# A change to a kernel

A Trainium2 kernel in raw Bass. Each change is traced through the code before it is run; then its result is given, and at the end why.

## The inputs

From the reference program:

~~~python
D_MODEL = 1024
BATCH = 1
SEQ = 256
DEPTH = 1
GLA_HEADS = 4
GLA_DK = D_MODEL // 16
GLA_DV = D_MODEL // 8
GLA_LOWRANK = 16
GLA_TAU = 16.0
GLA_CHUNK = 64
MOBA_HEADS = 4
MOBA_DH = 128
MOBA_BLOCK = 256
MOBA_TOPK = 3
MOBA_QCHUNK = 32
NUM_BUCKETS = 32
MAX_DISTANCE = 128
MAX_EXACT = NUM_BUCKETS // 2
D_FF = 2816
FFN_RES = 0.5
EPS = 1e-6
N_MOD = 9
GLA_QK_W = GLA_HEADS * GLA_DK
GLA_V_W = GLA_HEADS * GLA_DV
MOBA_W = MOBA_HEADS * MOBA_DH
IN_SIZES = (GLA_QK_W, GLA_QK_W, GLA_V_W, GLA_LOWRANK, GLA_V_W, MOBA_W, MOBA_W, MOBA_W, D_MODEL, D_MODEL)
IN_WIDTH = sum(IN_SIZES)
DEPTH_2 = 2
HEAD_DIM = 64
CONV_CH = 256
CONV_WIDTH = 3
HGRN_HEADS = 4
HGRN_DK = 64
HGRN_DV = 64
HGRN_QK = HGRN_HEADS * HGRN_DK
HGRN_WIDTH = HGRN_HEADS * HGRN_DV
CHUNK = 64
FOX_HEADS = 8
FOX_WIDTH = FOX_HEADS * HEAD_DIM
Q_BLOCK = 128
MIX_WIDTH = CONV_CH + HGRN_WIDTH + FOX_WIDTH
MIX_IN = sum(MIX_IN_SIZES)
MASK_VALUE = -1e30
_drawn_inputs = setup_inputs
def setup_inputs(seed=0):
    out = dict(first_inputs(seed))
    for name, value in second_inputs(seed + 1).items():
        if name != "x":
            out[name + "_2"] = value
    return out
def setup_inputs(seed=0):
    import zlib
    import numpy as np
    out = dict(_drawn_inputs(seed))
    spreads = {}
    factors = {'b_ada': 4.005,
     'norm_ff1': 4.383,
     'norm_mix': 2.799,
     'b_gla_lr': 5.848,
     'gla_norm': 6.442,
     'norm_ff2': 4.536,
     'ffn1_norm_2': 3.597,
     'hgrn_out_gain_2': 8.0,
     'fox_q_gain_2': 8.0,
     'fox_k_gain_2': 8.0,
     'ffn2_norm_2': 5.39}
    for name, (base, spread) in spreads.items():
        noise = np.random.default_rng([zlib.crc32(name.encode()), seed]).standard_normal(out[name].shape)
        drawn = base * np.exp(spread * noise) if base else spread * noise
        out[name] = __import__('jax').numpy.asarray(drawn.astype(out[name].dtype))
    for name, factor in factors.items():
        out[name] = (out[name] * factor).astype(out[name].dtype)
    return out
~~~

## The kernel

This version passes the check below. Parts that the changes do not touch are left out, as marked.

~~~python
from contextlib import ExitStack
import concourse.bass as bass
from concourse import mybir
import numpy as np
F32 = mybir.dt.float32
F32R = mybir.dt.float32r
U8 = mybir.dt.uint8
ALU = mybir.AluOpType
ACT = mybir.ActivationFunctionType
AX_X = mybir.AxisListType.X
P = 128
T = 256
TT = T // P
D = 1024
KD = D // P
F = 2816
KF = F // P
RING = 4
# ... lines 19 to 48 left out
def chunk_columns():
    cols, first = [], {}
    def add(name, counts):
        first[name] = len(cols)
        cols.extend(counts)
    def ffn(i):
        add(f"up{i}", [SLOT] * KF)
        add(f"down{i}", [KF // 2 * P] * (2 * KD))
    ffn(0)
    add("in0", [SLOT] * len(GLA_CHUNKS))
    add("branch", [KD * P] * KD)
    add("out0", [SLOT] * 4)
    ffn(1)
    for layer in (1, 2):
        ffn(2 * layer)
        add(f"in{layer}", [SLOT] * len(MIX_CHUNKS))
        add(f"out{layer}", [SLOT] * 4)
# ... lines 66 to 92 left out
C_IDENT, C_ANTI, C_HEAD, C_CAUSAL = 0, 128, 256, 384
# ... lines 94 to 118 left out
def build(nc, a, out):
    with ExitStack() as ctx:
        ctx.enter_context(nc.allow_non_contiguous_dma(reason="two vectors of a few elements"))
        def sb(name, shape, dt=F32):
            return ctx.enter_context(nc.sbuf_tensor(name, shape, dt))
        def sem(name):
            return ctx.enter_context(nc.semaphore(name))
# ... lines 126 to 142 left out
        sums, sq_pair = work[:, 0:2], work[:, 2:4]
# ... lines 144 to 151 left out
        ones = sb("ones", [P, P])
# ... lines 153 to 162 left out
        place_of_sq = ExitStack()
        negc_parts = place_of_sq.enter_context(nc.sbuf_tensor("negc_parts", [P, T], F32R))
        place_of_sq.close()
        sq = sb("sq", [P, T])
        stage = sq[:].rearrange("p (a c) -> p a c", a=2)
        rstd = sb("rstd", [P, T + TT])
        gain_f = sb("gain_f", [P, KD])
        wlr = sb("wlr", [P, KD, GLR_N])
        wlr_gain = sb("wlr_gain", [P, KD, GLR_N])
        ws = sb("ws", [P, 2, 2])
        wff = sb("wff", [P, 2, KD, FF_N])
        wgl = sb("wgl", [GLR_N, 256])
        rel = sb("rel", [NUM_BUCKETS, 4])
        fbias = sb("fbias", [8, 2])
        pick_parts = sb("pick_parts", [P, 8], F32R)
        ident_r = sb("ident_r", [P, P], F32R)
        causal_r = sb("causal_r", [P, P], F32R)
# ... lines 180 to 185 stand in the diff
        toe = sb("toe", [P, 4, T])
        toe_row = toe[0:4, 0:2].rearrange("p a t -> p (a t)")[:, 0:384]
        sumsq_f, sq_f = toe[:, 0:2], toe[:, 2:4]
        rstd_f = toe[:, 1]
        qk_sq = toe
        second = ExitStack()
        ada_second = second.enter_context(nc.sbuf_tensor("ada_second", [P, KD, 2, D // 2], F32))
        second.close()
        def ada_half(half_, k):
            if half_:
                return ada_second[:, k]
            at = (2, 3, RING + 2, RING + 3)[k // 2]
            return ada_first[:, at, k % 2 * D:(k % 2 + 1) * D].rearrange("p (a c) -> p a c", a=2)
        hidden = ExitStack()
        hhi = hidden.enter_context(nc.sbuf_tensor("hhi", [P, KF, T], F32R))
        hlo = hidden.enter_context(nc.sbuf_tensor("hlo", [P, KF, T], F32R))
        hidden.close()
        lv = sb("lv", [P, TT, 512])
        place_of_aq_ak = ExitStack()
        mix_hi = place_of_aq_ak.enter_context(nc.sbuf_tensor("mix_hi", [P, KD, T], F32R))
        place_of_aq_ak.close()
        aq = sb("aq", [P, 4, T])
        ak = sb("ak", [P, 4, T])
        av = sb("av", [P, TT, 512])
        gat = sb("gat", [P, 20, T])
        lq, lk = gat[:, 16:18], gat[:, 18:20]
        mask_in = gat[:, 16:20].rearrange("p a t -> p (a t)")
        early_sum = [toe[:].rearrange("p (a b) t -> p a (b t)", a=2), intra[:].rearrange("p (a b) c -> p a (b c)", a=2)]
# ... lines 214 to 219 stand in the diff
        prob_t = sb("prob_t", [P, 384])
        f_gate, f_log1p = [cross[0:8, 2 * i:2 * i + 2].rearrange("p a c -> p (a c)") for i in range(2)]
        negc = prob_t[0:8, 0:T]
        accs = ctx.enter_context(nc.psum_tensor("accs", [P, 1024], F32))
        psum = [ctx.enter_context(nc.psum_tensor(f"bank{i}", [P, 512], F32)) for i in range(2)]
        wide = ctx.enter_context(nc.psum_tensor("wide", [P, 1024], F32))
        ps_score = ctx.enter_context(nc.psum_tensor("ps_score", [P, 512], F32))
        ps_turn = ctx.enter_context(nc.psum_tensor("ps_turn", [P, 512], F32))
        acc = [accs[:, 0:512], accs[:, 512:1024]]
        ps_stat, ps_mod = psum
        def bank_pair(t):
            return (accs, wide)[t % 2][:].rearrange("p (a c) -> p a c", a=2)
        merged_hi = [hhi[:, (0, 2, 12, 14)[kk]:(0, 2, 12, 14)[kk] + 2] for kk in range(4)]
        merged_lo = [(hhi, hlo)[kk // 2][:, 16 + 2 * (kk % 2):18 + 2 * (kk % 2)] for kk in range(4)]
        ident = const[:, C_IDENT:C_IDENT + P]
        anti = const[:, C_ANTI:C_ANTI + P]
        same_head = const[:, C_HEAD:C_HEAD + P]
        causal = const[:, C_CAUSAL:C_CAUSAL + P]
        def pick(hd):
            return pick_parts[:, hd:hd + 1].to_broadcast([P, P])
        landed = [sem(f"landed{i}") for i in range(RING)]
        hi_ready = sem("hi_ready")
        lo_ready = sem("lo_ready")
        chunk_used = sem("chunk_used")
        evacuated = sem("evacuated")
        silu_ready = sem("silu_ready")
        hid_ready = sem("hid_ready")
        hhi_ready = sem("hhi_ready")
        hlo_ready = sem("hlo_ready")
        ada_landed = [sem(f"ada_landed{i}") for i in range(2)]
        early_landed = [sem(f"early_landed{i}") for i in range(2 * KD)]
        early_mod = sem("early_mod")
        early_step = sem("early_step")
# ... lines 253 to 258 stand in the diff
        consts = sem("consts")
        x_in = sem("x_in")
        set_up = sem("set_up")
        turned_a = sem("turned_a")
        vec_ready = sem("vec_ready")
        c_ready = sem("c_ready")
        x_turned = sem("x_turned")
        x_taken = sem("x_taken")
        mods = sem("mods")
        summed = sem("summed")
        squared, squared_f, pair_added, sum_clear = sem("squared"), sem("squared_f"), sem("pair_added"), sem("sum_clear")
        stat = sem("stat")
        rms = sem("rms")
        scaled = sem("scaled")
        ua_used = sem("ua_used")
        shift_parts = sem("shift_parts")
        wlr_scaled = sem("wlr_scaled")
        merged_ready = sem("merged_ready")
# ... lines 277 to 298 left out
        toe_psum, toe_sb, toe_out, toe_in = sem("toe_psum"), sem("toe_sb"), sem("toe_out"), sem("toe_in")
# ... lines 300 to 352 left out
        def tiles_of(tile, m, it=0, per=0):
# ... lines 354 to 356 left out
        def column(tile, m, it=0, per=0):
# ... lines 358 to 366 left out
        def out_bank(part, tt):
# ... lines 368 to 371 left out
            return ((ps_score, ps_turn), (ps_stat, ps_mod))[part - 1][tt]
        def score_bank(m, t):
            return ps_mod if m and t % 2 else ps_score
# ... lines 375 to 469 left out
        def _(pool):
            link = Chain(pool, pool_done)
            def ada_load(j, it=0):
                if j >= 2:
                    pool.wait_ge(ada_step, it * RING + j - 1)
# ... lines 475 to 498 left out
            def level_scale(m, l):
                s = LEVELS[l]
                dl, dr = halves(dec[:, l % 2], s)
                xl, xr = halves(xqk[:, l % 2], s)
# ... lines 503 to 508 left out
                nc.gpsimd.tensor_tensor(xr, halves(lq, s)[1], dr, ALU.mult).then_inc(xqk_ready, 1)
            def conv(m):
                x_, c_, b_, y, tmp = gat[:, 4:6], gat[:, 6:8], gat[:, 12:14], u[:, 0:2], gat[:, 10:12]
                pool.wait_ge(evacuated, 2 + UNIT[f"in{m}"] + [name for name, _, _ in MIX_CHUNKS].index("g12") + 1)
                link(nc.gpsimd.tensor_tensor(x_, x_, c_, ALU.mult))
                def tap(w, hp):
                    at = B_CONV + 6 * (m - 1) + 2 * w + hp
                    return vec_b[:, at:at + 1]
                for hp in range(2):
                    link(nc.gpsimd.tensor_scalar(y[:, hp], x_[:, hp], tap(2, hp), 1.0, ALU.mult, ALU.mult))
                for w, back in ((1, 1), (0, 2)):
                    for hp in range(2):
                        link(nc.gpsimd.tensor_scalar(tmp[:, hp], x_[:, hp], tap(w, hp), 1.0, ALU.mult, ALU.mult))
                    link(nc.gpsimd.tensor_tensor(y[:, :, back:T], y[:, :, back:T], tmp[:, :, 0:T - back], ALU.add))
                nc.gpsimd.tensor_tensor(y, y, b_, ALU.mult).then_inc(conv_ready, 1)
            def mixer(m):
                if m:
                    pool.wait_ge(evacuated, 2 + UNIT[f"up{2 * m}"] + 1)
# ... lines 527 to 533 stand in the diff
                        level_scale(m, l - 1)
                    if 0 <= l < len(LEVELS) - 1:
                        level_diffs(m, l)
                    if m == 0 and 1 <= s < 2 * KD - 1:
                        ada_load(5 * KD + 1 + s)
                if m:
                    conv(m)
            pool.dma_start(const[:], a["shape_constants"]).then_inc(consts, 16)
            pool.wait_ge(early_step, KD + 4)
            ada_load(0)
            ada_load(1)
            pool.dma_start(mask_in, a["level_masks"]).then_inc(masks_in, 16)
            ada_load(2)
            ada_load(3)
            with pool.Fori(0, 4, 2) as it:
                for t in range(KD):
                    ada_load(4 + t, it)
            for t in range(2 * KD, KF):
# ... lines 552 to 557 left out
        def _(act):
# ... lines 559 to 606 left out
            def ffn(i):
# ... lines 608 to 626 left out
                if i == 0:
                    act.wait_ge(toe_sb, 1)
                    act.dma_start(scratch[:], toe_row).then_inc(toe_out, 16)
# ... lines 630 to 685 left out
            def mixer(m):
                n0, e0 = seg(f"in{m}")
                steps = STEPS[m]
                z, t_, l_ = gat[:, 8:10], gat[:, 4:6], gat[:, 6:8]
                w = LIN_DV[m] * 4 // P
                lin = u[:, LIN_AT[m]:LIN_AT[m] + w]
                xs = xqk[:].rearrange("p a b t -> p (a b) t")[:, 0:w]
                ds = dec.rearrange("p a b t -> p (a b) t")[:, 0:w]
                for s in range(steps):
# ... lines 695 to 698 left out
                    if s == (LIN_FIRST[m] - 1 if m else 1):
# ... lines 700 to 705 left out
                        if m:
                            link(nc.scalar.activation(gat[:, 12:14], z, ACT.Exp, scale=-1.0))
# ... lines 708 to 711 left out
                        if m:
                            for hp in range(2):
                                j = 2 * (m - 1) + hp
                                ins = nc.scalar.activation(gat[:, 14 + hp], gat[:, 12 + hp], ACT.Ln, bias=1.0,
# ... lines 716 to 753 left out
                    if m == 0 and s == LIN_OUT[m] + 2:
                        nc.scalar.activation(ds, gat[:, 0:w], ACT.Silu).then_inc(gate_sig, 1)
# ... lines 756 to 758 left out
                if m == 0:
                    act.wait_ge(evacuated, 2 + e0 + steps)
                    nc.scalar.activation(gat[:, 4:20], gat[:, 4:20], ACT.Sigmoid).then_inc(gate_sig, 1)
                else:
                    act.wait_ge(evacuated, 2 + e0 + steps)
                    nc.scalar.activation(ds, gat[:, 0:w], ACT.Silu).then_inc(gate_sig, 1)
# ... lines 765 to 802 left out
            act.wait_ge(toe_out, 16)
            act.dma_start(toe[:], bass.AP(scratch, 0, [[1, P], [384, 4], [1, T]])).then_inc(toe_in, 16)
# ... lines 805 to 817 left out
        def _(dve):
# ... lines 819 to 854 left out
            def norm(name, tiles=range(KD)):
                g, b = norm_gain(name)
                q = SPLITS.index("in0u" if name == "in0" else name)
                def low_part(k):
                    dve.wait_ge(uhi_ready, KD * q + k + 1)
                    nc.vector.scalar_tensor_tensor(out=ulo[:, k], in0=u[:, k], scalar=b[:, k:k + 1],
                                                   in1=uhi[:, k].bitcast(F32), op0=ALU.add, op1=ALU.subtract
# ... lines 862 to 868 left out
            def clear_sums(name):
# ... lines 870 to 873 left out
                nc.vector.memset(sums, 0.0).then_inc(sum_clear, 1)
                dve.wait_ge(sum_clear, n + 1)
            def add_pair(name, count, p, it=0, signal=True):
# ... lines 877 to 880 left out
                ins = nc.vector.tensor_tensor(sums, sums, sq_pair, ALU.add)
                if name == "final":
                    dve.wait_ge(squared_f, it * 2 + count)
                    ins = nc.vector.tensor_tensor(sumsq_f, sumsq_f, sq_f, ALU.add)
# ... lines 885 to 888 left out
            def fold():
                return nc.vector.tensor_tensor(sumsq[:], sums[:, 0], sums[:, 1], ALU.add)
            def sums_done(name):
                if name == "final":
                    link(nc.vector.tensor_tensor(sumsq_f[:, 0], sumsq_f[:, 0], sumsq_f[:, 1], ALU.add))
# ... lines 894 to 899 left out
            def final_norms():
                dve.wait_ge(stat_f, 1)
                link(nc.vector.tensor_scalar(sq_f[:, 0], ps_stat[:, 0:T], EPS, EPS * EPS * D, ALU.mult, ALU.add))
                nc.vector.tensor_tensor(sumsq_f[:, 0], ps_stat[:, T:2 * T], sq_f[:, 0], ALU.add).then_inc(mean_f, 1)
# ... lines 904 to 908 left out
            def early_sum_step(half_, k):
# ... lines 910 to 913 left out
                else:
                    dve.wait_ge(early_step, half_ * KD + k - first)
                    ins = nc.vector.scalar_tensor_tensor(out=dst, in0=ada_half(half_, k), scalar=c_act[:, k:k + 1],
                                                         in1=dst, op0=ALU.mult, op1=ALU.add)
                ins.then_inc(early_step, 1)
            def early_take(half_):
                def four(tile, at):
                    return tile[:, at:at + 2 * KD].rearrange("p (a k) -> p a k", a=2)[:, :, 4 * half_:4 * half_ + 4]
                g = gain[:, 0, 4 * half_:4 * half_ + 4]
                dve.wait_ge(early_mod, half_ + 1)
                link(nc.vector.tensor_tensor(four(mod, 0), four((ps_mod, ps_turn)[half_], 0), four(vec_a, A_ADA), ALU.add))
                link(nc.vector.tensor_scalar(g, four(mod, 0)[:, 1], 1.0, None, ALU.add))
                ins = nc.vector.tensor_tensor(g, g, vec_a[:, A_FF1 + 4 * half_:A_FF1 + 4 * half_ + 4], ALU.mult)
                if half_:
                    ins.then_inc(mods, 1)
                    dve.wait_ge(mods, 1)
                else:
                    link(ins)
            def ada_sum(j, it=0):
                k, g = j % KD, j // KD
# ... lines 934 to 940 stand in the diff
                    dve.wait_ge(ada_step, it * RING + j)
# ... lines 942 to 947 stand in the diff
                    dst, bias = mod[:, lo:lo + KD], vec_a[:, A_ADA + lo:A_ADA + lo + KD]
                else:
                    dst = mod[:, bass.ds(it * RING + lo, KD)]
                    bias = vec_a[:, bass.ds(it * RING + A_ADA + lo, KD)]
                dve.wait_ge(mod_ready, it + 2 * (g + 3))
                nc.vector.tensor_tensor(dst, ps_mod[:, 0:KD], bias, ALU.add).then_inc(mod_taken, 1)
            def gain_make(j, at):
                link(nc.vector.tensor_scalar(gain[:, j], mod[:, (3 * j + 1) * KD:(3 * j + 2) * KD], 1.0, None, ALU.add))
                nc.vector.tensor_tensor(gain[:, j], gain[:, j], vec_a[:, at:at + 8], ALU.mult).then_inc(mods, 1)
            def ffn(i, first_scale=None):
                n0, e0 = seg(f"up{i}")
                def step(t, it=0):
                    g = it * RING + KF * i + t + 1
                    ps = acc[(e0 + t) % 2]
                    if i == 0:
                        dve.wait_ge(silu_ready, g)
                        nc.vector.tensor_tensor(hid[:, t % 2], silu[:, t % 2], ps[:, T:2 * T], ALU.mult
# ... lines 965 to 967 left out
                    else:
                        pair = gate_up[:, t % 2]
                        dve.wait_ge(chunk_used, it * RING + RING + n0 + t + 1)
                        if i == 1:
                            banks = bank_pair(t)
                            nc.vector.reduce_sum(ws[:, t % 2], banks[:, :, T:T + 2], AX_X)
# ... lines 974 to 982 left out
                        if i == 1:
                            ins = nc.vector.scalar_tensor_tensor(out=pair[:, 1], in0=pair[:, 1], scalar=ws[:, t % 2, 1:2],
                                                                 in1=pair[:, 0], op0=ALU.add, op1=ALU.mult)
                        else:
                            ins = nc.vector.tensor_tensor(pair[:, 1], pair[:, 0], pair[:, 1], ALU.mult)
                        ins.then_inc(hid_ready, 1)
                    dve.wait_ge(hhi_ready, g)
                    src = hid[:, t % 2] if i == 0 else gate_up[:, t % 2, 1]
                    nc.vector.tensor_tensor(tiles_of(hlo, t, it, RING), src, tiles_of(hhi, t, it, RING).bitcast(F32),
                                            ALU.subtract).then_inc(hlo_ready, 1)
                if i:
                    split_ahead(n0)
                    first_scale()
                    for t in range(RING):
                        step(t)
                    with dve.Fori(1, (KF - HI_LEAD) // RING) as it:
                        for t in range(RING):
                            step(t, it)
                    for t in range((KF - HI_LEAD) // RING * RING, KF):
                        step(t)
                else:
# ... lines 1004 to 1009 stand in the diff
                    for l in range(2):
                        g = vec_b[:, B_MIX + 8 * l:B_MIX + 8 * l + 8].unsqueeze(2).to_broadcast([P, KD, FF_N])
                        nc.vector.tensor_tensor(wff[:, l], wff[:, l], g, ALU.mult).then_inc(wff_ready, 1)
                    dve.wait_ge(mod_taken, 1)
                    link(nc.vector.tensor_scalar(half[:, 0:8], mod[:, 2 * KD:3 * KD], 0.5, None, ALU.mult))
                n0, e0 = seg(f"down{i}")
                g = residual_gate(i)
                after = next_gain(f"down{i}")
                name = {0: "in0", 1: "final", 2: "in1", 3: "up4", 4: "in2"}.get(i)
                if name:
                    clear_sums(name)
                def down(t, it=0):
                    if t % 2 == 0:
                        split_ahead(n0 + t, it)
                        if i == 0:
                            ada_sum(2 + KF + t, it)
                    else:
# ... lines 1027 to 1040 left out
                        nc.vector.scalar_tensor_tensor(out=hm, in0=acc[(e0 + m) % 2][:, 0:T], scalar=gm, in1=hm,
                                                       op0=ALU.mult, op1=ALU.add).then_inc(evacuated, 1)
# ... lines 1043 to 1059 left out
            def log_gates(m):
                z, l_, la, t_ = gat[:, 8:10], gat[:, 6:8], gat[:, 10:12], gat[:, 4:6]
                dve.wait_ge(l_ready, [1, 2, 4][m])
                link(nc.vector.scalar_tensor_tensor(out=la, in0=z, scalar=0.0, in1=l_, op0=ALU.min, op1=ALU.subtract))
                if m:
                    dve.wait_ge(l_ready, 2 * m + 1)
                    link(nc.vector.tensor_tensor(la, la, gat[:, 14:16], ALU.add))
                for hp in range(2):
                    for tt in range(TT):
                        v = la[:, hp, tt * P:(tt + 1) * P]
                        ins = nc.vector.tensor_tensor_scan(bcum[:, hp, tt * P:(tt + 1) * P], v, v, 0.0, ALU.add, ALU.bypass)
                ins.then_inc(bcum_ready, 1)
                if m:
                    nc.vector.scalar_tensor_tensor(out=t_, in0=z, scalar=0.0, in1=l_, op0=ALU.max, op1=ALU.add
# ... lines 1074 to 1080 left out
            def forget_gates(m):
# ... lines 1082 to 1085 left out
                link(nc.vector.tensor_tensor_scan(negc, f_gate, f_gate, 0.0, ALU.add, ALU.bypass))
# ... lines 1087 to 1106 left out
            def softmax(m, t):
# ... lines 1108 to 1111 left out
                nc.vector.reduce_max(st[:, 0:1], ps[:, 0:P], AX_X)
                link(nc.vector.reduce_max(st[:, 1:2], ps[:, P:3 * P], AX_X))
# ... lines 1114 to 1145 left out
            def take(m, s):
# ... lines 1147 to 1161 left out
                else:
                    c = int(name[1:])
                    dst = gat[:, c:c + 2]
                if name == "g12" and m == 0:
                    v.wait_ge(mod_ready, 2 * (GROUPS + 2))
                if m == 0 and s < 2:
                    banks = bank_pair(s)
                    ins = v.reduce_sum(ws[:, s], banks[:, :, T:T + 2], AX_X)
# ... lines 1170 to 1206 left out
            def mixer(m):
# ... lines 1208 to 1210 left out
                xs = xqk[:].rearrange("p a b t -> p (a b) t")[:, 0:w]
                ds = dec.rearrange("p a b t -> p (a b) t")[:, 0:w]
                for s in range(STEPS[m]):
                    if m and s == 0:
                        split_lo(n0 + LO_LEAD)
                        scale_of(f"in{m}")
                        take(m, 0)
                        dve.wait_ge(f_ready, m)
                        link(nc.vector.tensor_tensor(f_gate, ps_score[0:8, 0:T], rstd[0:8, 0:T], ALU.mult))
                        nc.vector.tensor_scalar(f_gate, f_gate, fbias[:, m - 1:m], None, ALU.add
                                                ).then_inc(f_taken, 1)
                        continue
                    if m == 0 and s == 0:
                        split_lo(n0 + LO_LEAD)
                        root("in0")
                        take(0, 0)
                        dve.wait_ge(pe_glr, 1)
                        nc.vector.tensor_copy(ws_glr, ps_turn[0:GLR_N, T:T + 1])
                        link(nc.vector.tensor_tensor(glr, ps_turn[0:GLR_N, 0:T], rstd[0:GLR_N, 0:T], ALU.mult))
                        nc.vector.tensor_scalar(glr, glr, ws_glr, None, ALU.add).then_inc(dve_glr, 1)
                        norm("in0", range(4))
                        dve.wait_ge(pe_z, 1)
                        for hp in range(2):
                            ins = nc.vector.tensor_scalar(gat[:, 8 + hp], ps_score[:, hp * T:(hp + 1) * T],
# ... lines 1235 to 1240 stand in the diff
                        log_gates(m)
                    if m and s in (Q_AT, K_AT):
                        dve.wait_ge(evacuated, 2 + e0 + s)
                        qk_square(m, aq if s == Q_AT else ak)
                    if m and s in (Q_AT + 1, K_AT + 1):
                        qk_norm(m, s == K_AT + 1)
                    for side in range(2):
                        att_phase(m, att_slot(m, s, side))
                        if m == 0 and s == 2 and side == 0:
                            log_gates(m)
                        if side == 0:
                            split_lo_half(n0 + s + LO_LEAD, 0)
                        if m and side == 0 and s == LIN_FIRST[m]:
                            keys(m)
                        if side == 0 and s == LIN_OUT[m] + (m == 0):
                            dve.wait_ge(lin_ready, m + 1)
                            nc.vector.tensor_copy(lin, wide[:, 0:w * T].rearrange("p (k t) -> p k t", t=T)
                                                  ).then_inc(lin_taken, 1)
                    if m and s == STEPS[m] - 1:
                        split_mixed_lo(m, PAIRS[m][:3])
                    take(m, s)
                    l = s - LIN_FIRST[m] - 1
                    if 0 <= l < len(LEVELS):
                        level_take(m, l)
                    split_lo_half(n0 + s + LO_LEAD, 1)
                    if m and s == LIN_FIRST[m]:
# ... lines 1267 to 1272 stand in the diff
                        split_mixed_lo(m, range(4))
                if m:
                    split_ahead(FIRST[f"out{m}"])
                    lin_gate(m, lin, xs, ds)
                    split_mixed_lo(m, PAIRS[m][3:])
                if m == 0:
                    n0, e0 = seg("branch")
                    dve.wait_ge(gate_sig, 2)
                    for t in range(KD):
                        split_ahead(n0 + t)
                        if t in (3, 5, 7):
                            split_merged(t // 2 - 1)
                        ps = acc[(e0 + t) % 2]
                        dve.wait_ge(chunk_used, RING + n0 + t + 1)
                        nc.vector.tensor_tensor(u[:, t], ps[:, 0:T], gat[:, 4 + t], ALU.mult)
                        ins = nc.vector.tensor_tensor(silu[:, t % 2], ps[:, T:2 * T], gat[:, 12 + t], ALU.mult)
                        ins.then_inc(evacuated, 1)
                        dve.wait_ge(evacuated, 2 + e0 + t + 1)
                        ins = nc.vector.tensor_tensor(u[:, t], u[:, t], silu[:, t % 2], ALU.add)
# ... lines 1292 to 1295 left out
                if m == 0:
                    group_take(GROUPS - 1)
# ... lines 1298 to 1307 left out
                for t in range(4):
                    dve.wait_ge(chunk_used, RING + n0 + t + 1)
                    ps = acc[(e0 + t) % 2]
                    if m == 0:
                        for j in range(2):
                            g = mod[:, 5 * KD + 2 * t + j:5 * KD + 2 * t + j + 1]
                            ins = nc.vector.scalar_tensor_tensor(out=h[:, 2 * t + j], in0=ps[:, j * T:(j + 1) * T],
                                                                 scalar=g, in1=h[:, 2 * t + j],
                                                                 op0=ALU.mult, op1=ALU.add)
                    else:
                        ins = nc.vector.tensor_tensor(h[:, 2 * t:2 * t + 2], ps[:].rearrange("p (a t) -> p a t", a=2),
                                                      h[:, 2 * t:2 * t + 2], ALU.add)
                    ins.then_inc(evacuated, 1)
                    for k in (2 * t, 2 * t + 1):
                        gained_lo(SPLITS.index(FOLLOWS[f"out{m}"]), next_gain(f"out{m}"), k)
                    if t == 0 and m:
                        split_ahead(n0 + 1)
                    if t in (1, 2):
                        split_ahead(n0 + t + 1)
                    if t < 3:
                        add_pair(name, t + 1, t)
                add_pair(name, 4, 3, signal=False)
# ... lines 1330 to 1340 stand in the diff
            nc.vector.tensor_copy(vec_a[:, 0:A_ROWS], ps_score[:, 0:A_ROWS])
            ins = nc.vector.tensor_copy(vec_b[:, 0:B_ROWS], ps_score[:, P:P + B_ROWS])
            ins.then_inc(vec_ready, 1)
            dve.wait_ge(vec_ready, 1)
            link(nc.vector.tensor_scalar(vec_a[:, A_FQ:A_FQ + 2], vec_a[:, A_FQ:A_FQ + 2], ATT_DH[1] ** -0.5, None,
                                         ALU.mult))
            dve.wait_ge(c_ready, 1)
            for k in range(KD):
                early_sum_step(0, k)
            root("up0")
            for k in (DIRECT, DIRECT + 1):
                early_sum_step(1, k)
            split_lo(0)
            early_take(0)
            dve.wait_ge(x_taken, KD)
            norm("up0", range(4))
            for k in range(DIRECT + 2, KD):
                early_sum_step(1, k)
# ... lines 1359 to 1370 left out
            link(nc.vector.tensor_tensor(lbt[:, 8:10], lbt[:, 4:6], lbt[:, 6:8], ALU.add))
# ... lines 1372 to 1375 left out
            link(nc.vector.tensor_tensor(lb[:, 2:4], lbt[:, 0:2], lbt[:, 2:4], ALU.add))
            link(nc.vector.tensor_tensor(lb[:, 2:4], lb[:, 2:4], lbt[:, 0:2], ALU.subtract))
            link(nc.vector.tensor_scalar(lb[:, 0:4], lb[:, 0:4], 0.0, 1.0, ALU.max, ALU.min))
            link(nc.vector.tensor_scalar(lb[:, 4:8], lb[:, 0:4], -1.0, 1.0, ALU.mult, ALU.add))
# ... lines 1380 to 1388 left out
        def _(pe):
# ... lines 1390 to 1454 left out
                waits = KD * SPLITS.index("in0u")
                vh, vl = kview(whi, n % RING, KD, 256), kview(wlo, n % RING, KD, 256)
                for k in range(KD):
                    pe.wait_ge(ulo_ready, waits + k + 1)
                    for tt in range(TT):
                        c, d = slice(tt * P, (tt + 1) * P), dst[:, tt * 256:(tt + 1) * 256]
                        mm(d, uhi[:, k, c], vh[:, k], start=k == 0 and tt == 0, stop=False)
                        mm(d, uhi[:, k, c], vl[:, k], start=False, stop=False)
                        ins = mm(d, ulo[:, k, c], vh[:, k], start=False, stop=k == KD - 1 and tt == 1)
                return ins
            def token_tiles(n, dst, tiles):
                vh, vl = kview(whi, n % RING, KD, 256), kview(wlo, n % RING, KD, 256)
                for tt in tiles:
                    c = slice(tt * P, (tt + 1) * P)
                    for k in range(KD):
                        d = dst[:, tt * 256:(tt + 1) * 256]
                        mm(d, uhi[:, k, c], vh[:, k], start=k == 0, stop=False)
# ... lines 1472 to 1481 stand in the diff
            def early_tile(half_, k):
                pe.wait_ge(early_landed[half_ * KD + k], 16)
                for j in range(KD):
                    ins = mm(early_column(half_, j), ada_half(half_, k)[:, j // 4, j % 4 * P:(j % 4 + 1) * P], c_act[:, k:k + 1],
                             start=k == 0 and j == 0, stop=False)
            def early_group(half_):
                pe.wait_ge(early_step, KD if half_ == 0 else 2 * KD - DIRECT)
                for j in range(KD):
                    ins = mm(early_column(half_, j), early_sum[half_][:, j // 4, j % 4 * P:(j % 4 + 1) * P], ones[:, 0:1],
# ... lines 1491 to 1498 stand in the diff
                ins = mm(ps_stat[:, 0:T], ones[:], sumsq[:], start=True, stop=True)
                if i > 2:
                    for tt in range(TT):
                        ins = mm(ps_stat[:, T + tt:T + tt + 1], sumsq[:, tt * P:(tt + 1) * P], ones[:, 0:1],
                                 start=True, stop=True)
                ins.then_inc(stat, 1)
            def final_norms():
                pe.wait_ge(summed, 3)
                mm(ps_stat[:, 0:T], ones[:], sumsq[:], start=True, stop=True).then_inc(stat, 1)
                mm(ps_stat[:, T:2 * T], ones[:], sumsq_f[:, 0], start=True, stop=True).then_inc(stat_f, 1)
            def ffn(i, stats=None):
                n0, e0 = seg(f"up{i}")
                waits = KD * SPLITS.index(f"up{i}")
                def step(t, it=0):
                    if i == 0 and t % KD == KD - 1:
                        group_sum(t // KD, it)
                    chunk_in(n0 + t, it)
# ... lines 1516 to 1539 left out
                def down(t, it=0):
                    if i == 0 and t == 1:
                        group_sum(2, it)
# ... lines 1543 to 1564 left out
            def turn_out(part):
                ks = OUT_PARTS[part]
                pe.wait_ge(evacuated, 2 + UNIT["down5"] + ks[-1] + 1)
                for k in ks:
                    for tt in range(TT):
                        ins = nc.tensor.transpose(out_bank(part, tt)[:, (k - ks[0]) * P:(k - ks[0] + 1) * P],
                                                  h[:, k, tt * P:(tt + 1) * P], ident)
# ... lines 1572 to 1574 left out
            def level_scores(m, l):
# ... lines 1576 to 1581 left out
                for hd in range(4):
                    r, hp = slice(64 * (hd % 2), 64 * (hd % 2) + 64), hd // 2
                    key = xqk[:, l % 2] if s else lk
                    query = xqk[:, l % 2] if s else lq
# ... lines 1586 to 1614 left out
            def lin_norm(m):
                pe.wait_ge(lin_sq, m + 1)
                w = LIN_DV[m] * 4 // P
                xs = xqk[:].rearrange("p a b t -> p (a b t)")
                for j in range(w // 2):
                    ins = mm(wide[:, j * 512:(j + 1) * 512], ones[:] if m == 0 else same_head,
                             xs[:, j * 512:(j + 1) * 512], start=True, stop=True)
                ins.then_inc(lin_stat, 1)
            def att_scores(m, t):
# ... lines 1624 to 1636 left out
                for dst, qs, n in ((ps[:, 0:P], slice(0, P), P), (ps[:, P:3 * P], slice(P, T), T)):
                    mm(dst, q[:, qs], k[:, 0:n], start=True, stop=False)
                    if m == 0:
                        ins = mm(dst, anti, toe[:, t, T - n:T], start=False, stop=True)
# ... lines 1641 to 1644 left out
            def att_turn(m, t):
# ... lines 1646 to 1649 left out
                for j in range(3):
                    ins = nc.tensor.transpose(ps_turn[:, j * P:(j + 1) * P], prob[:, j * P:(j + 1) * P], ident)
# ... lines 1652 to 1663 left out
                mm(dst[:, P:T], vals[1], prob_t[:, 2 * P:3 * P], start=False, stop=True).then_inc(att_ready, 1)
            def att_phase(m, t):
                if t is None:
                    return
                if 0 <= t < ATT_HEADS[m]:
                    att_scores(m, t)
                if 1 <= t < ATT_HEADS[m] + 1:
                    att_turn(m, t - 1)
                if 2 <= t < ATT_HEADS[m] + 2:
                    att_out(m, t - 2)
            def qk_stat(m, j):
                c = 2 * (m - 1) + j
                for half_, ps in enumerate((ps_turn, ps_score)):
                    pe.wait_ge(qk_squared, 2 * c + half_ + 1)
                    mm(ps[:], same_head, qk_sq[:].rearrange("p k t -> p (k t)")[:, 512 * half_:512 * half_ + 512],
                       start=True, stop=True).then_inc(qk_summed, 1)
            def mixer(m):
# ... lines 1681 to 1687 stand in the diff
                    dst = acc[(e0 + s) % 2]
                    if m == 0 and s == 0:
                        pe.wait_ge(shift_parts, 1)
                        shift_tiles(n0, bank_pair(0), e0, waits).then_inc(chunk_used, 1)
                        norm("in0")
                        pe.wait_ge(wlr_scaled, 1)
                        for k in range(KD):
                            mm(ps_turn[0:GLR_N, 0:T], wlr_gain[:, k], h[:, k], start=k == 0, stop=k == KD - 1)
                        shift = norm_gain("in0")[1]
# ... lines 1697 to 1703 stand in the diff
                        for k in range(KD):
                            ins = mm(ps_score[0:FF_N, 0:T], wff[:, m - 1, k], h[:, k], start=k == 0, stop=k == KD - 1)
                        ins.then_inc(f_ready, 1)
                        norm(f"in{m}")
                    elif m == 0 and s == 1:
                        second_of_in0(n0 + 1)
                    elif m == 0 and s == 2:
                        third_of_in0(n0 + 2, dst).then_inc(chunk_used, 1)
                    for side in range(2):
                        if s < (1 if m else 3):
                            continue
                        if IN_CHUNKS[m][s][2] == "t":
                            ins = token_tiles(n0 + s, dst, [side])
                        else:
                            ins = feature_tiles(n0 + s, dst, [side], 256, KD)
                        if side:
                            ins.then_inc(chunk_used, 1)
                        att_phase(m, att_slot(m, s, side))
# ... lines 1722 to 1765 left out
            pe.sem_inc(chunk_used, RING)
# ... lines 1767 to 1773 left out
            pe.sem_inc(mod_ready, 4)
            pe.wait_ge(set_up, 4)
            for k in range(KD + 2):
                if k >= 2:
                    pe.wait_ge(x_taken, k - 1)
                if k < KD:
                    for tt in range(TT):
                        at = k % 2 * 512 + tt * P
                        ins = nc.tensor.transpose(wide[:, at:at + P],
                                                  xt[:, tt * D + k * P:tt * D + (k + 1) * P], ident)
                    ins.then_inc(x_turned, 1)
                if k >= 2:
                    ins = mm(ps_stat[:, 0:T], ones[:], x_sq[k - 2], start=k == 2, stop=k == KD + 1)
# ... lines 1787 to 1819 left out
~~~

## The check

Each version is built for the chip and then run in the instruction-level simulator with its race detector on. The run must end, and the outputs must be finite and agree with the reference within bounds. A version can fail by a data race, a semaphore race, a deadlock, NaN or inf, wrong values, a read of memory that it has not written, or a refusal by the build. The simulator fills memory that was never written with NaN and refuses most reads of bytes that still belong to an earlier tile.

## Change 1, to the kernel above

~~~diff
--- before.py
+++ after.py
@@ -180,6 +180,8 @@
         lb = sb("lb", [P, 8])
         lbt = sb("lbt", [P, 12])
         st_max = sb("st_max", [P, 2, 8])
+        quadrants = sb("quadrants", [P, 32])
+        in_block = sb("in_block", [P, KD, 4])
         scratch = nc.dram_tensor("bias_by_distance", [4, 384], F32)
         intra = sb("intra", [P, 8, P])
         level_mask = sb("level_mask", [P, len(LEVELS) - 1, P], U8)
@@ -214,6 +216,9 @@
         piece_sums = [intra[:].rearrange("p a c -> p (a c)")] * 5 + [gat[:, 12:16].rearrange("p a t -> p (a t)")] * 2
         bcum = sb("bcum", [P, 2, T])
         xqk = sb("xqk", [P, 2, 2, T])
+        pieces_turned = [toe[:].rearrange("p a t -> p (a t)")] * 4 + [
+            xqk[:].rearrange("p a b t -> p (a b t)"), gat[:, 4:8].rearrange("p a t -> p (a t)"),
+            xqk[:].rearrange("p a b t -> p (a b t)")]
         x_sq = [work[:, k] for k in range(4)] + [xqk[:, k // 2, k % 2] for k in range(4)]
         cross = sb("cross", [P, 4, P])
         prob = sb("prob", [P, 384])
@@ -253,6 +258,7 @@
         masks_in, later, intra_clear = sem("masks_in"), sem("later"), sem("intra_clear")
         wff_ready = sem("wff_ready")
         ada_step = sem("ada_step")
+        blocks_turned, blocks_added = sem("blocks_turned"), sem("blocks_added")
         mod_ready = sem("mod_ready")
         mod_taken = sem("mod_taken")
         small = sem("small")
@@ -527,7 +533,7 @@
                     nc.gpsimd.memset(in_turn[:], 0.0).then_inc(qz_clear, 1)
                 for s in range(STEPS[m]):
                     if m == 0 and s == 2:
-                        pool.wait_ge(mod_ready, 2 * (4 + 3))
+                        pool.wait_ge(blocks_added, 2 * (5 + 1))
                         nc.gpsimd.memset(intra[:], 0.0).then_inc(intra_clear, 1)
                     l = s - LIN_FIRST[m]
                     if 1 <= l < len(LEVELS):
@@ -934,7 +940,7 @@
                 dst, w = piece_sums[g], ada_raw[:, j % 2]
                 dve.wait_ge(ada_landed[j % 2], it * (16 * RING // 2) + 16 * (j // 2 + 1))
                 if k == 0:
-                    if g:
+                    if g and g != 5:
                         group_take(g - 1, it)
                     ins = nc.vector.tensor_scalar(dst, w, c_act[:, k:k + 1], None, ALU.mult)
                 else:
@@ -942,6 +948,17 @@
                     ins = nc.vector.scalar_tensor_tensor(out=dst, in0=w, scalar=c_act[:, k:k + 1], in1=dst,
                                                          op0=ALU.mult, op1=ALU.add)
                 ins.then_inc(ada_step, 1)
+                if k == KD - 1 and g != 4:
+                    blocks_add(g, it)
+            def blocks_add(g, it=0):
+                dve.wait_ge(ada_step, it * RING + (g + 1) * KD)
+                dve.wait_ge(blocks_added, it + 2 * (g + 1))
+                if g == 3:
+                    dve.wait_ge(toe_out, 16)
+                nc.vector.transpose(pieces_turned[g], piece_sums[g]).then_inc(blocks_turned, 2)
+                dve.wait_ge(blocks_turned, it + 2 * (g + 1))
+                nc.vector.reduce_sum(in_block[:].rearrange("p k c -> p (k c)"),
+                                     pieces_turned[g].rearrange("p (b i) -> p b i", i=32), AX_X).then_inc(blocks_added, 2)
             def group_take(g, it=0):
                 lo = (2 + g) * KD
                 if isinstance(it, int):
@@ -1004,6 +1021,7 @@
                     up_turns(dve, i, step)
                 if i == 0:
                     dve.wait_ge(toe_psum, 1)
+                    dve.wait_ge(blocks_added, 2 * (3 + 1))
                     nc.vector.tensor_tensor(toe_row, ps_turn[0:4, 0:384], prob_t[0:4, :], ALU.add
                                             ).then_inc(toe_sb, 1)
                     dve.wait_ge(later, 16 * len(later_loads))
@@ -1235,6 +1253,7 @@
                                                           vec_a[:, A_BGL + hp:A_BGL + hp + 1], None, ALU.add)
                         ins.then_inc(z_ready, 1)
                         norm("in0", range(4, KD))
+                        blocks_add(4)
                         ada_sum(5 * KD)
                         continue
                     if m and s == LIN_FIRST[m]:
@@ -1267,6 +1286,8 @@
                         forget_gates(m)
                     if m == 0 and s == LIN_OUT[m] + 2:
                         lin_gate(m, lin, xs, ds)
+                    if m == 0 and s == 3:
+                        group_take(4)
                     if m == 0 and s < 2 * KD:
                         ada_sum(5 * KD + s)
                     if m == 0 and s == STEPS[m] - 2:
@@ -1330,11 +1351,15 @@
                 sums_done(name)
             dve.sem_inc(lo_ready, RING)
             dve.sem_inc(evacuated, 2)
+            dve.sem_inc(blocks_added, 2)
             for tile, value in ((ones, 1.0), (eps, EPS), (zero8, 0.0), (half8, 0.5)):
                 nc.vector.memset(tile[:], value).then_inc(set_up, 1)
             dve.wait_ge(consts, 16)
             nc.vector.tensor_tensor(pick_parts[:], const[:, C_IDENT:C_IDENT + 8], const[:, C_IDENT + 32:C_IDENT + 40],
                                     ALU.add)
+            link(nc.vector.tensor_tensor(quadrants[:], ident[:, 0:32], ident[:, 32:64], ALU.add))
+            link(nc.vector.tensor_tensor(quadrants[:], quadrants[:], ident[:, 64:96], ALU.add))
+            link(nc.vector.tensor_tensor(quadrants[:], quadrants[:], ident[:, 96:128], ALU.add))
             nc.vector.tensor_copy(ident_r[:], ident)
             nc.vector.tensor_copy(causal_r[:], causal).then_inc(set_up, 1)
             dve.wait_ge(turned_a, 1)
@@ -1472,10 +1497,6 @@
                         mm(d, uhi[:, k, c], vl[:, k], start=False, stop=False)
                         ins = mm(d, ulo[:, k, c], vh[:, k], start=False, stop=k == KD - 1)
                 return ins
-            def mod_vector(sums):
-                for j in range(KD):
-                    ins = mm(ps_mod[:, j:j + 1], sums[:, j * P:(j + 1) * P], ones[:, 0:1], start=True, stop=True)
-                ins.then_inc(mod_ready, 2)
             def early_column(half_, j):
                 at = j // 4 * KD + 4 * half_ + j % 4
                 return (ps_mod, ps_turn)[half_][:, at:at + 1]
@@ -1491,8 +1512,10 @@
                              start=half_ == 0, stop=half_ == 0 or j == KD - 1)
                 ins.then_inc(early_mod, 1)
             def group_sum(g, it=0):
-                pe.wait_ge(ada_step, it * RING + (g + 1) * KD)
-                mod_vector(piece_sums[g])
+                pe.wait_ge(blocks_added, it + 2 * (g + 2))
+                for c in range(4):
+                    ins = mm(ps_mod[32 * c:32 * c + 32, 0:KD], quadrants[:], in_block[:, :, c], start=True, stop=True)
+                ins.then_inc(mod_ready, 2)
             def norm(name):
                 i = STATS.index(name)
                 pe.wait_ge(summed, i + (i > 2))
@@ -1681,7 +1704,7 @@
                 n0, e0 = seg(f"in{m}")
                 waits = KD * SPLITS.index(f"in{m}")
                 for s in range(STEPS[m]):
-                    if m == 0 and s in (9, 17):
+                    if m == 0 and s in (3, 9, 17):
                         group_sum(4 + s // 8)
                     chunk_in(n0 + s)
                     bank_free(e0 + s)
@@ -1697,7 +1720,6 @@
                         for k in range(KD):
                             ins = mm(ps_turn[0:GLR_N, T:T + 1], wlr[:, k], shift[:, k:k + 1], start=k == 0, stop=k == KD - 1)
                         ins.then_inc(pe_glr, 1)
-                        group_sum(4)
                     elif s == 0:
                         first_tiles(n0, dst, waits).then_inc(chunk_used, 1)
                         pe.wait_ge(wff_ready, 2)
~~~

### Trace

**Step 1, the hunks.**
- New SBUF: `quadrants` [128,32] and `in_block` [128,8,4], 128 B each per partition.
- `pieces_turned`: `toe` for g 0..3, `xqk` for 4, `gat[:,4:8]` for 5, `xqk` for 6.
- New semaphores `blocks_turned` and `blocks_added`.
- Pool's `intra` memset waits `blocks_added` 12 instead of `mod_ready` 14.
- `ada_sum` skips `group_take(4)` at g 5 and calls `blocks_add` at k 7 unless g is 4.
- `blocks_add`: DVE transpose, then `reduce_sum`.
- `toe_row` write gets a wait on `blocks_added` 8.
- `blocks_add(4)` goes into mixer step 0, `group_take(4)` into step 3.
- Start-up adds `sem_inc(blocks_added, 2)` and three linked adds into `quadrants`.
- PE `mod_vector` is replaced by four matmuls into `ps_mod` partitions 32c..32c+31; `group_sum(4)` moves from s 0 to s 3.

**Step 2, arithmetic.** The DVE transposes 32x32 blocks independently, as the Trainium skill's Vector page says. So turned[32a+r, 32b+i] = sums[32a+i, 32b+r]. The reduction gives block sum b at partition 32a+r, with b = 4k+c in `in_block`. `quadrants[p,m]` is 1 where p%32 = m. The matmul for c puts the total of column 128k+32c+m at partition 32c+m, column k. The old code put column j*128+p at partition p, column j. These agree.

**Step 3, operands.** `quadrants[:]` is 128x32, so M is 32; the moving operand is [128,8] with step 4. Outputs start at 0, 32, 64, 96, which are legal column tiles. Do four `start=True` matmuls in one bank clear one another? The PSUM page gives the zero region as bank times written quadrants, so each clears its own quadrant. The transpose operands are 128x1024 fp32 on both sides: `toe` 4*256, `xqk` 2*2*256, `gat` 4*256, `intra` 8*128. The transpose's dtype limits are not stated by the Trainium skill.

**Step 4, semaphore counts.** `blocks_added` starts at 2. g=0 waits 2 and leaves 4; g=2 leaves 8; g=4 leaves 12; g=6 leaves 16. `group_sum(g)` waits 2(g+2): 4, 8, 12, 16. `blocks_turned` reaches 2(g+1), the value awaited. With `it` 0 and 2 in the up loop, python g=0 stands for groups 0 and 1: waits 2 then 4, PE waits 4 then 6. The step of two matches.

**Step 5, the down loop.** Down handles j = 24..39 through `ada_sum(2 + KF + t, it)`. Could the real group 4 be run under python g=3? PE has `if i == 0 and t == 1: group_sum(2, it)`, which suggests an eight-step loop with `it` 0 and 2 on PE. If DVE loops likewise, `g != 4` skips nothing: group 4 is added in the loop, the count is 12 before the mixer, and `blocks_add(4)` makes it 14. `group_sum(5)` would then pass its wait of 14 early and race with `in_block`. If DVE is unrolled for i=0, j=39 has g=4 and the count is as in step 4. The DVE lines that drive `down` are left out, so this stays open and supports no verdict alone.

**Step 6, reuse of `in_block` and `ps_mod`.** `blocks_add(g+1)` follows `group_take(g)`, which waits `mod_ready` 2(g+3), signalled by the last of PE's four matmuls. For g=4 the take is at s 3 and `blocks_add(5)` at s 7, so PE has read first. PE overwrites `ps_mod` for group 5 only after `blocks_added` 14, raised by a DVE instruction queued after that take. Between s 0 and 3 the printed steps use `accs`, `wide`, `ps_turn`, `ps_score`, `ps_stat`; the second chunk's helper is not printed.

**Step 7, circular waits at s 3.** PE's `group_sum(4)` needs 12, signalled by DVE in s 0. DVE's `group_take(4)` comes after `take(0,3)` and needs PE's s 3 start. No cycle. Group 3 waits `toe_out`: DVE's own `toe_sb` precedes it, and ACT issues the DMA after that. This cannot close a loop.

**Step 8, `toe`.** Early sums lie in `toe` until PE's `early_group(0)`; `early_take(0)` waits `early_mod` before `blocks_add(0)`. `toe_row` is written after count 8, hence after the reduction of group 2. Group 3 overwrites it only after the scratch DMA. ACT's load back into `toe` waits only `toe_out` in print; whether `ffn(0)` precedes it, which would tie it to the later evacuations, falls in omitted lines.

**Step 9, `intra` and `xqk` at s 0.** Group 4 reads `intra` and writes `xqk`, then reduces. Pool's memset at s 2 waits for 12, so both are finished; Pool's `level_scale` writes of `xqk` come later on that queue. `ada_sum(5*KD)` writes `gat[:,12:16]`, not `intra`.

**Step 10, groups 5 and 6.** Group 5 turns into `gat[:,4:8]` at s 7. `t_` and `l_` serve `log_gates` at s 2. g12 must follow the last `ada_sum` at s 15, which points to g4 at about s 12 of 20; the chunk list is not printed. Group 6 turns into `xqk` at s 15, and `lin_gate` precedes `ada_sum` in the same trip if `LIN_OUT[0]+2` is at most 15. With about seven scaled levels from about s 3 that is likely.

**Step 11, `quadrants` and moved reads.** Its adds use `link` after `consts`, before any `blocks_added` from a reduction, so PE reads it complete. `group_take(4)` writes mod columns 48..55, the third block's shift, first needed after the mixer's steps. Space grows by 256 B; the total cannot be formed.

**Step 12, weighing.** No printed line shows a fault. The riskiest access is PE's read of `in_block`, closed by `blocks_added` at 2(g+2), provided group 4 is counted once. The second risk is the hidden timing of `toe` and `xqk`. The forecast is a pass with real doubt; a failure would most likely be a data race from the down loop.

Verdict before the run: it passes the check (chance of passing: 62 in 100).

### Result

The version passed the check. It also gave the right result on a Trainium2 chip.

## Why change 1 passed

A near version read memory that it had not written, or went out of bounds:

~~~text
RuntimeError: Attempt to read data for sbuf tensor quadrants (id: 59) accessed memory that's potentially conflicting with
  - hlo (line 201, 
~~~

From that version to this one (the hunks that bear on the fault; 7 others are left out):

~~~diff
--- before.py
+++ after.py
@@ -181,4 +181,6 @@
         lbt = sb("lbt", [P, 12])
         st_max = sb("st_max", [P, 2, 8])
+        quadrants = sb("quadrants", [P, 32])
+        in_block = sb("in_block", [P, KD, 4])
         scratch = nc.dram_tensor("bias_by_distance", [4, 384], F32)
         intra = sb("intra", [P, 8, P])
@@ -212,11 +214,10 @@
         mask_in = gat[:, 16:20].rearrange("p a t -> p (a t)")
         early_sum = [toe[:].rearrange("p (a b) t -> p a (b t)", a=2), intra[:].rearrange("p (a b) c -> p a (b c)", a=2)]
-        quadrants = sb("quadrants", [P, 32])
-        in_block = sb("in_block", [P, KD, 4])
         piece_sums = [intra[:].rearrange("p a c -> p (a c)")] * 5 + [gat[:, 12:16].rearrange("p a t -> p (a t)")] * 2
         bcum = sb("bcum", [P, 2, T])
         xqk = sb("xqk", [P, 2, 2, T])
-        pieces_turned = [xqk[:].rearrange("p a b t -> p (a b t)")] * 5 + [gat[:, 4:8].rearrange("p a t -> p (a t)"),
-                                                                          xqk[:].rearrange("p a b t -> p (a b t)")]
+        pieces_turned = [toe[:].rearrange("p a t -> p (a t)")] * 4 + [
+            xqk[:].rearrange("p a b t -> p (a b t)"), gat[:, 4:8].rearrange("p a t -> p (a t)"),
+            xqk[:].rearrange("p a b t -> p (a b t)")]
         x_sq = [work[:, k] for k in range(4)] + [xqk[:, k // 2, k % 2] for k in range(4)]
         cross = sb("cross", [P, 4, P])
@@ -948,8 +949,11 @@
                                                          op0=ALU.mult, op1=ALU.add)
                 ins.then_inc(ada_step, 1)
-                if k == KD - 1:
+                if k == KD - 1 and g != 4:
                     blocks_add(g, it)
             def blocks_add(g, it=0):
                 dve.wait_ge(ada_step, it * RING + (g + 1) * KD)
+                dve.wait_ge(blocks_added, it + 2 * (g + 1))
+                if g == 3:
+                    dve.wait_ge(toe_out, 16)
                 nc.vector.transpose(pieces_turned[g], piece_sums[g]).then_inc(blocks_turned, 2)
                 dve.wait_ge(blocks_turned, it + 2 * (g + 1))
@@ -1018,4 +1022,5 @@
                 if i == 0:
                     dve.wait_ge(toe_psum, 1)
+                    dve.wait_ge(blocks_added, 2 * (3 + 1))
                     nc.vector.tensor_tensor(toe_row, ps_turn[0:4, 0:384], prob_t[0:4, :], ALU.add
                                             ).then_inc(toe_sb, 1)
@@ -1249,4 +1254,5 @@
                         ins.then_inc(z_ready, 1)
                         norm("in0", range(4, KD))
+                        blocks_add(4)
                         ada_sum(5 * KD)
                         continue
~~~

The easiest place to break is where the new buffers lie. `hidden.close()` gives back the space of `hhi` and `hlo`, so every `sb(...)` after it may land on those bytes, while the feed-forward steps write them through `tiles_of(hlo, ...)`. PE reads `quadrants` and `in_block` in `group_sum`, which runs inside those steps. This version allocates both after `st_max`, before `hidden` opens, so they stay outside the reused range.

The near version made them after `early_sum`, past `hidden.close()`. Its message names `quadrants` as conflicting with `hlo`, which is that overlap; which instruction did the read is not printed, likely a `group_sum` matmul.

It also turned groups 0 to 4 into `xqk`, likewise allocated after the close; that clash is likely but was not the one reported. Here groups 0 to 3 use `toe`, allocated before `hidden`. Group 4 is held back by `g != 4` and turned in mixer step 0 by `blocks_add(4)`. The `toe` reuse is kept ordered by `dve.wait_ge(blocks_added, 2 * (3 + 1))` before the `toe_row` write and `dve.wait_ge(toe_out, 16)` before group 3. The deciding rule comes from the code's allocation order and the message.

The trace in hindsight. The forecast was right, but the trace missed the real danger. Step 11 treats placement only as "Space grows by 256 B", and no step compares `quadrants` or `in_block` with the closed `hidden` range; step 12 names `in_block` for its count, not its place. What supports the pass is the semaphore count in step 4 and the `toe` order in step 8. The pass settles for this run step 5's doubt about group 4 being counted twice, step 8's about the load back into `toe`, and step 10's about `gat[:,4:8]` and `xqk`. Steps 5, 8 and 10 rested on left-out lines, and step 10's "about s 12 of 20" and "seven scaled levels" were guesses. The chip run settles step 3's doubt about the fp32 transpose.

To carry over. When a change adds a buffer to a kernel that closes an allocation scope and reuses its space, check on which side of the close the buffer is made, and whether its life crosses that of the tensors sharing the space.
